# Reordered PSUM ring plan for the mLSTM heads and the PEER query projections, with matching engine loops and explicit waits

A Trainium2 kernel in raw Bass, reviewed for correctness before it was run.

## The reference

~~~python
import jax
import jax.numpy as jnp
from jax import lax
import numpy as np
D_MODEL = 1024
BATCH = 1
SEQ = 512
DEPTH = 1
DEC_BATCH = 8
DEC_SEQ = 1
PAST_LEN = 4096
PAGE_SIZE = 128
HEAD_DIM = 64
W_MIX = D_MODEL
W_ATT = W_MIX // 2
W_MLSTM = W_MIX - W_ATT
H_ATT = W_ATT // HEAD_DIM
H_MLSTM = W_MLSTM // HEAD_DIM
DILATIONS = ((128, 1), (512, 4), (2048, 16))
MAX_WINDOW = 2048
ATT_BLOCK = 128
ROPE_THETA = 10000.0
CONV_W = 4
MLSTM_CHUNK = 64
PEER_HEADS = 8
PEER_NKEYS = 128
PEER_EXPERTS = PEER_NKEYS * PEER_NKEYS
PEER_DKEY = 256
PEER_TOPK = 16
PEER_BLOCK = 256
PROJ_SIZES = (W_ATT, W_ATT, W_ATT, 2 * W_MLSTM, W_MLSTM, 2 * H_MLSTM, W_MLSTM)
PROJ = sum(PROJ_SIZES)
EPS = 1e-6
NEG = -1e30
kernel_name = 'hymba_dilated_mlstm_peer_step'
def rms_norm(x, g):
    xf = x.astype(jnp.float32)
    y = xf * lax.rsqrt(jnp.mean(xf * xf, axis=-1, keepdims=True) + EPS)
    return (y * g.astype(jnp.float32)).astype(x.dtype)
def rope(x, pos):
    half = HEAD_DIM // 2
    inv = ROPE_THETA ** (-jnp.arange(half, dtype=jnp.float32) / half)
    ang = pos.astype(jnp.float32)[:, None] * inv[None, :]
    cos = jnp.cos(ang)[None, :, None, :]
    sin = jnp.sin(ang)[None, :, None, :]
    xf = x.astype(jnp.float32)
    x1, x2 = xf[..., :half], xf[..., half:]
    return jnp.concatenate([x1 * cos - x2 * sin, x1 * sin + x2 * cos], axis=-1).astype(x.dtype)
def in_projection(x, norm_g, w_in):
    z = jnp.einsum('btd,dp->btp', rms_norm(x, norm_g), w_in)
    offs = [int(o) for o in np.cumsum((0,) + PROJ_SIZES)]
    return tuple(z[..., offs[i]:offs[i + 1]] for i in range(len(PROJ_SIZES)))
def attn_qkv(aq, ak, av, pos, qn_g, kn_g):
    B, T = aq.shape[:2]
    q = rope(rms_norm(aq.reshape(B, T, H_ATT, HEAD_DIM), qn_g), pos)
    k = rope(rms_norm(ak.reshape(B, T, H_ATT, HEAD_DIM), kn_g), pos)
    v = av.reshape(B, T, H_ATT, HEAD_DIM)
    return q, k, v
def dilated_branch_prompt(q, k, v, window, dilation):
    B, S, H, Dh = q.shape
    span = window // dilation
    L = S // dilation
    nb = -(-L // ATT_BLOCK)
    Lp = nb * ATT_BLOCK
    def to_blocks(t):
        t = t.reshape(B, L, dilation, H, Dh)
        t = jnp.pad(t, ((0, 0), (0, Lp - L), (0, 0), (0, 0), (0, 0)))
        return t.reshape(B, nb, ATT_BLOCK, dilation, H, Dh)
    def with_prev(t):
        prev = jnp.pad(t[:, :-1], ((0, 0), (1, 0), (0, 0), (0, 0), (0, 0), (0, 0)))
        return jnp.concatenate([prev, t], axis=2)
    qb = to_blocks(q)
    kb = with_prev(to_blocks(k))
    vb = with_prev(to_blocks(v))
    s = jnp.einsum('bnqrhd,bnkrhd->bnrhqk', qb, kb).astype(jnp.float32) * (HEAD_DIM ** -0.5)
    blk = jnp.arange(nb)[:, None]
    qi = blk * ATT_BLOCK + jnp.arange(ATT_BLOCK)[None, :]
    ki = (blk - 1) * ATT_BLOCK + jnp.arange(2 * ATT_BLOCK)[None, :]
    dist = qi[:, :, None] - ki[:, None, :]
    mask = (dist >= 0) & (dist <= span) & (ki[:, None, :] >= 0)
    s = jnp.where(mask[None, :, None, None], s, NEG)
    m = jnp.max(s, axis=-1, keepdims=True)
    p = jnp.exp(s - m)
    l = jnp.sum(p, axis=-1, keepdims=True)
    o = jnp.einsum('bnrhqk,bnkrhd->bnqrhd', p / l, vb.astype(jnp.float32))
    o = o.reshape(B, Lp, dilation, H, Dh)[:, :L].reshape(B, S, H, Dh)
    lse = (m + jnp.log(l))[..., 0]
    lse = jnp.transpose(lse, (0, 1, 4, 2, 3)).reshape(B, Lp, dilation, H)[:, :L].reshape(B, S, H)
    return o, lse
def dilated_branch_sample(q, k_all, v_all, base, window, dilation):
    span = window // dilation
    T = q.shape[1]
    qpos = PAST_LEN + jnp.arange(T)
    kpos = qpos[:, None] - dilation * jnp.arange(span + 1)[None, :]
    valid = kpos >= base
    idx = jnp.clip(kpos - base, 0, k_all.shape[1] - 1)
    kg = k_all[:, idx]
    vg = v_all[:, idx]
    s = jnp.einsum('bthd,btjhd->bthj', q, kg).astype(jnp.float32) * (HEAD_DIM ** -0.5)
    s = jnp.where(valid[None, :, None, :], s, NEG)
    m = jnp.max(s, axis=-1, keepdims=True)
    p = jnp.exp(s - m)
    l = jnp.sum(p, axis=-1, keepdims=True)
    o = jnp.einsum('bthj,btjhd->bthd', p / l, vg.astype(jnp.float32))
    return o, (m + jnp.log(l))[..., 0]
def merge_branches(outs, lses):
    w = jax.nn.softmax(jnp.stack(lses, axis=0), axis=0)
    return jnp.einsum('nbth,nbthd->bthd', w, jnp.stack(outs, axis=0))
def mlstm_scan(q, k, v, ig, lf, C0, n0, m0, chunk):
    B, T, H, Dh = q.shape
    nc = T // chunk
    def chunks(t):
        t = t.astype(jnp.float32)
        return jnp.moveaxis(t.reshape((B, nc, chunk) + t.shape[2:]), 1, 0)
    causal = jnp.tril(jnp.ones((chunk, chunk), dtype=bool))
    def step(carry, inp):
        C, n, m = carry
        qc, kc, vc, igc, lfc = inp
        b = jnp.cumsum(lfc, axis=1)
        log_d = b[:, :, None, :] - b[:, None, :, :] + igc[:, None, :, :]
        log_d = jnp.where(causal[None, :, :, None], log_d, NEG)
        m_inter = b + m[:, None, :]
        m_t = jnp.maximum(m_inter, jnp.max(log_d, axis=2))
        sd = jnp.einsum('bthd,bshd->btsh', qc, kc) * jnp.exp(log_d - m_t[:, :, None, :])
        scale_inter = jnp.exp(m_inter - m_t)
        num = scale_inter[..., None] * jnp.einsum('bhvk,bthk->bthv', C, qc) + jnp.einsum('btsh,bshv->bthv', sd, vc)
        den = scale_inter * jnp.einsum('bhk,bthk->bth', n, qc) + jnp.sum(sd, axis=2)
        h = num / jnp.maximum(jnp.abs(den), jnp.exp(-m_t))[..., None]
        m_new = m_t[:, -1]
        decay = jnp.exp(b[:, -1] + m - m_new)
        w_s = jnp.exp(b[:, -1:] - b + igc - m_new[:, None])
        C_new = decay[..., None, None] * C + jnp.einsum('bsh,bshv,bshk->bhvk', w_s, vc, kc)
        n_new = decay[..., None] * n + jnp.einsum('bsh,bshk->bhk', w_s, kc)
        return (C_new, n_new, m_new), h
    carry0 = (C0.astype(jnp.float32), n0.astype(jnp.float32), m0.astype(jnp.float32))
    (C, n, m), hs = lax.scan(step, carry0, (chunks(q), chunks(k), chunks(v), chunks(ig), chunks(lf)))
    h = jnp.moveaxis(hs, 0, 1).reshape(B, T, H, Dh)
    return h, C, n, m
def mlstm_mixer(mqk, mv, mg, mo, conv_buf, C0, n0, m0, conv_w, conv_b, b_gates, norm_g, chunk):
    B, T = mqk.shape[:2]
    xcat = jnp.concatenate([conv_buf.astype(mqk.dtype), mqk], axis=1)
    conv = conv_b + conv_w[0] * xcat[:, 0:T]
    for j in range(1, CONV_W):
        conv = conv + conv_w[j] * xcat[:, j:j + T]
    qk = jax.nn.silu(conv)
    q = qk[..., :W_MLSTM].reshape(B, T, H_MLSTM, HEAD_DIM)
    k = qk[..., W_MLSTM:].reshape(B, T, H_MLSTM, HEAD_DIM) * (HEAD_DIM ** -0.5)
    v = mv.reshape(B, T, H_MLSTM, HEAD_DIM)
    gates = mg.astype(jnp.float32) + b_gates.astype(jnp.float32)
    ig = gates[..., :H_MLSTM]
    lf = jax.nn.log_sigmoid(gates[..., H_MLSTM:])
    h, C, n, m = mlstm_scan(q, k, v, ig, lf, C0, n0, m0, chunk)
    h = rms_norm(h, norm_g.reshape(H_MLSTM, HEAD_DIM)).reshape(B, T, W_MLSTM)
    out = (jax.nn.sigmoid(mo.astype(jnp.float32)) * h).astype(mqk.dtype)
    return out, C, n, m, xcat[:, T:]
def peer_ffn(h, w_query, qnorm_g, subkeys, u, v):
    B, T, D = h.shape
    n = B * T
    nblk = -(-n // PEER_BLOCK)
    hb_all = jnp.pad(h.reshape(n, D), ((0, nblk * PEER_BLOCK - n), (0, 0))).reshape(nblk, PEER_BLOCK, D)
    half = PEER_DKEY // 2
    def block(hb):
        q = rms_norm(jnp.einsum('td,dq->tq', hb, w_query).reshape(PEER_BLOCK, PEER_HEADS, PEER_DKEY), qnorm_g)
        s1 = jnp.einsum('thc,hnc->thn', q[..., :half], subkeys[:, 0]).astype(jnp.float32)
        s2 = jnp.einsum('thc,hnc->thn', q[..., half:], subkeys[:, 1]).astype(jnp.float32)
        v1, i1 = lax.top_k(s1, PEER_TOPK)
        v2, i2 = lax.top_k(s2, PEER_TOPK)
        cand = (v1[..., :, None] + v2[..., None, :]).reshape(PEER_BLOCK, PEER_HEADS, PEER_TOPK * PEER_TOPK)
        sc, ci = lax.top_k(cand, PEER_TOPK)
        e = (jnp.take_along_axis(i1, ci // PEER_TOPK, axis=-1) * PEER_NKEYS
             + jnp.take_along_axis(i2, ci % PEER_TOPK, axis=-1))
        g = jax.nn.softmax(sc, axis=-1).reshape(PEER_BLOCK, PEER_HEADS * PEER_TOPK)
        e = e.reshape(PEER_BLOCK, PEER_HEADS * PEER_TOPK)
        a = jax.nn.gelu(jnp.einsum('td,ted->te', hb, u[e]).astype(jnp.float32), approximate=False)
        return jnp.einsum('te,ted->td', (g * a).astype(hb.dtype), v[e])
    out = lax.map(block, hb_all).reshape(nblk * PEER_BLOCK, D)[:n]
    return out.reshape(B, T, D)
def layer_output(x, att, mh, w_out, norm2_g, w_query, qnorm_g, subkeys, u, v):
    B, T = x.shape[:2]
    mix = jnp.concatenate([att.reshape(B, T, W_ATT).astype(x.dtype), mh], axis=-1)
    x = x + jnp.einsum('btm,md->btd', mix, w_out)
    return x + peer_ffn(rms_norm(x, norm2_g), w_query, qnorm_g, subkeys, u, v)
def setup_inputs(seed: int = 0) -> dict:
    key = jax.random.key(seed)
    ks = jax.random.split(key, 24)
    f32 = jnp.float32
    def nrm(k, shape, scale):
        return scale * jax.random.normal(k, shape, f32)
    wb = min(MAX_WINDOW, PAST_LEN)
    forget_bias = jnp.linspace(3.0, 6.0, H_MLSTM, dtype=f32)
    b_gates = jnp.concatenate([nrm(ks[8], (DEPTH, H_MLSTM), 0.1),
                               forget_bias[None, :] + nrm(ks[9], (DEPTH, H_MLSTM), 0.1)], axis=-1)
    return {
        'x_prompt': nrm(ks[0], (BATCH, SEQ, D_MODEL), 1.0),
        'x_sample': nrm(ks[1], (DEC_BATCH, DEC_SEQ, D_MODEL), 1.0),
        'cache_attn_k': nrm(ks[2], (DEPTH, DEC_BATCH, wb, H_ATT, HEAD_DIM), 1.0),
        'cache_attn_v': nrm(ks[3], (DEPTH, DEC_BATCH, wb, H_ATT, HEAD_DIM), 1.0),
        'state_mlstm_C': nrm(ks[4], (DEPTH, DEC_BATCH, H_MLSTM, HEAD_DIM, HEAD_DIM), 0.1),
        'state_mlstm_n': nrm(ks[5], (DEPTH, DEC_BATCH, H_MLSTM, HEAD_DIM), 0.1),
        'state_mlstm_m': nrm(ks[6], (DEPTH, DEC_BATCH, H_MLSTM), 0.5),
        'state_mlstm_conv': nrm(ks[7], (DEPTH, DEC_BATCH, CONV_W - 1, 2 * W_MLSTM), 1.0),
        'norm1_g': 1.0 + nrm(ks[10], (DEPTH, D_MODEL), 0.02),
        'w_in': nrm(ks[11], (DEPTH, D_MODEL, PROJ), D_MODEL ** -0.5),
        'att_qnorm_g': 1.0 + nrm(ks[12], (DEPTH, HEAD_DIM), 0.02),
        'att_knorm_g': 1.0 + nrm(ks[13], (DEPTH, HEAD_DIM), 0.02),
        'b_gates': b_gates,
        'mlstm_conv_w': nrm(ks[14], (DEPTH, CONV_W, 2 * W_MLSTM), CONV_W ** -0.5),
        'mlstm_conv_b': nrm(ks[15], (DEPTH, 2 * W_MLSTM), 0.02),
        'mlstm_norm_g': 1.0 + nrm(ks[16], (DEPTH, W_MLSTM), 0.02),
        'w_out': nrm(ks[17], (DEPTH, W_MIX, D_MODEL), W_MIX ** -0.5),
        'norm2_g': 1.0 + nrm(ks[18], (DEPTH, D_MODEL), 0.02),
        'peer_w_query': nrm(ks[19], (DEPTH, D_MODEL, PEER_HEADS * PEER_DKEY), D_MODEL ** -0.5),
        'peer_qnorm_g': 1.0 + nrm(ks[20], (DEPTH, PEER_DKEY), 0.02),
        'peer_subkeys': nrm(ks[21], (DEPTH, PEER_HEADS, 2, PEER_NKEYS, PEER_DKEY // 2), (PEER_DKEY // 2) ** -0.5),
        'peer_u': nrm(ks[22], (DEPTH, PEER_EXPERTS, D_MODEL), D_MODEL ** -0.5),
        'peer_v': nrm(ks[23], (DEPTH, PEER_EXPERTS, D_MODEL), PEER_HEADS ** -0.5),
    }
def reference(x_prompt, x_sample, cache_attn_k, cache_attn_v, state_mlstm_C, state_mlstm_n, state_mlstm_m,
              state_mlstm_conv, norm1_g, w_in, att_qnorm_g, att_knorm_g, b_gates, mlstm_conv_w, mlstm_conv_b,
              mlstm_norm_g, w_out, norm2_g, peer_w_query, peer_qnorm_g, peer_subkeys, peer_u, peer_v):
    B, S = x_prompt.shape[:2]
    DB, DS = x_sample.shape[:2]
    wb_prompt = min(MAX_WINDOW, S)
    base = PAST_LEN - cache_attn_k.shape[2]
    pos_p = jnp.arange(S, dtype=jnp.int32)
    pos_s = PAST_LEN + jnp.arange(DS, dtype=jnp.int32)
    chunk_p = min(MLSTM_CHUNK, S)
    dt = x_prompt.dtype
    xp, xs = x_prompt, x_sample
    kp_l, vp_l, ks_l, vs_l = [], [], [], []
    cp_l, n_p_l, mp_l, bp_l = [], [], [], []
    cs_l, n_s_l, ms_l, bs_l = [], [], [], []
    for li in range(DEPTH):
        pw = (peer_w_query[li], peer_qnorm_g[li], peer_subkeys[li], peer_u[li], peer_v[li])
        mw = (mlstm_conv_w[li], mlstm_conv_b[li], b_gates[li], mlstm_norm_g[li])
        aq, ak, av, mqk, mv, mg, mo = in_projection(xp, norm1_g[li], w_in[li])
        q, k, v = attn_qkv(aq, ak, av, pos_p, att_qnorm_g[li], att_knorm_g[li])
        res = [dilated_branch_prompt(q, k, v, w, d) for (w, d) in DILATIONS]
        att = merge_branches([r[0] for r in res], [r[1] for r in res])
        zC = jnp.zeros((B, H_MLSTM, HEAD_DIM, HEAD_DIM), dt)
        zn = jnp.zeros((B, H_MLSTM, HEAD_DIM), dt)
        zm = jnp.zeros((B, H_MLSTM), dt)
        zconv = jnp.zeros((B, CONV_W - 1, 2 * W_MLSTM), dt)
        mh, C, n, m, cb = mlstm_mixer(mqk, mv, mg, mo, zconv, zC, zn, zm, *mw, chunk_p)
        xp = layer_output(xp, att, mh, w_out[li], norm2_g[li], *pw)
        kp_l.append(k[:, S - wb_prompt:])
        vp_l.append(v[:, S - wb_prompt:])
        cp_l.append(C.astype(dt))
        n_p_l.append(n.astype(dt))
        mp_l.append(m.astype(dt))
        bp_l.append(cb)
        aq, ak, av, mqk, mv, mg, mo = in_projection(xs, norm1_g[li], w_in[li])
        q, k, v = attn_qkv(aq, ak, av, pos_s, att_qnorm_g[li], att_knorm_g[li])
        k_all = jnp.concatenate([cache_attn_k[li].astype(k.dtype), k], axis=1)
        v_all = jnp.concatenate([cache_attn_v[li].astype(v.dtype), v], axis=1)
        res = [dilated_branch_sample(q, k_all, v_all, base, w, d) for (w, d) in DILATIONS]
        att = merge_branches([r[0] for r in res], [r[1] for r in res])
        mh, C, n, m, cb = mlstm_mixer(mqk, mv, mg, mo, state_mlstm_conv[li], state_mlstm_C[li],
                                      state_mlstm_n[li], state_mlstm_m[li], *mw, DS)
        xs = layer_output(xs, att, mh, w_out[li], norm2_g[li], *pw)
        ks_l.append(k)
        vs_l.append(v)
        cs_l.append(C.astype(dt))
        n_s_l.append(n.astype(dt))
        ms_l.append(m.astype(dt))
        bs_l.append(cb)
    new_k_prompt = jnp.stack(kp_l)
    new_v_prompt = jnp.stack(vp_l)
    new_k_sample = jnp.stack(ks_l)
    new_v_sample = jnp.stack(vs_l)
    new_C_prompt = jnp.stack(cp_l)
    new_n_prompt = jnp.stack(n_p_l)
    new_m_prompt = jnp.stack(mp_l)
    new_conv_prompt = jnp.stack(bp_l)
    new_C_sample = jnp.stack(cs_l)
    new_n_sample = jnp.stack(n_s_l)
    new_m_sample = jnp.stack(ms_l)
    new_conv_sample = jnp.stack(bs_l)
    return (xp, xs, new_k_prompt, new_v_prompt, new_k_sample, new_v_sample,
            new_C_prompt, new_n_prompt, new_m_prompt, new_conv_prompt,
            new_C_sample, new_n_sample, new_m_sample, new_conv_sample)
_drawn_inputs = setup_inputs
def setup_inputs(seed=0):
    import zlib
    import numpy as np
    out = dict(_drawn_inputs(seed))
    spreads = {}
    factors = {'att_qnorm_g': 7.507,
     'att_knorm_g': 2.824,
     'mlstm_norm_g': 2.905,
     'norm2_g': 3.147,
     'peer_qnorm_g': 3.573}
    for name, (base, spread) in spreads.items():
        noise = np.random.default_rng([zlib.crc32(name.encode()), seed]).standard_normal(out[name].shape)
        drawn = base * np.exp(spread * noise) if base else spread * noise
        out[name] = jnp.asarray(drawn.astype(out[name].dtype))
    for name, factor in factors.items():
        out[name] = (out[name] * factor).astype(out[name].dtype)
    return out
~~~

## The kernel before

This version passed the check below.

Parts that the change does not touch are left out, as marked.

~~~python
import math
import concourse.bass as bass
from concourse import mybir
F32 = mybir.dt.float32
BF16 = mybir.dt.bfloat16
U32 = mybir.dt.uint32
ALU = mybir.AluOpType
ACT = mybir.ActivationFunctionType
AX = mybir.AxisListType
P = 128
D = 1024
KT = D // P
SEQ = 512
DB = 8
NT = SEQ + DB
HALF = NT // 2
NPT = SEQ // P
NTT = NPT + 1
H = 8
DH = 64
WID = H * DH
CW = 4
TOPK = 16
NKEYS = 128
EPS = 1e-6
NEG = -1e30
LOWEST = -3.0e38
NCACHE = 2048
DIL = ((128, 1), (512, 4), (2048, 16))
GC = 4
NG = NKEYS // GC
TB = 40
NBLK = NT // TB
QUADS = TB // 4
PAIRS = QUADS // 2
RING = 5
C_IDENT, C_IOTA, C_MASK, C_CAUSAL, C_COS, C_SIN, C_SEL, C_SELH, C_COL, C_END = 0, 128, 256, 768, 896, 1056, 1216, 1224, 1232, 1296
P_G1, P_G2, P_GQN, P_CW, P_CB, P_GQ, P_GK, P_GM, P_BG8, P_M0, P_N0, P_END = (
    0, 8, 16, 18, 50, 58, 122, 186, 698, 700, 701, 768)
WGROUPS = ["mqk0", "mqk1", "q", "k", "v", "mv", "mo", "wo0", "wo1", "wq0", "wq1", "wq2", "wq3"]
def rows(i):
    return P if i < NPT else DB
def psum_plan():
    u = [("n1", f) for f in range(2)]
    u += [(g, f) for g in ("gi", "gf") for f in range(2)]
    u += [("mqk", c, f) for c in range(8) for f in range(2)]
    u += [(g, i) for g in ("q", "k", "v") for i in range(NTT)]
    u += [("mv", NPT), ("sq",), ("sk",)]
    for i in range(NPT):
        u += [("qb", b) for b in (2 * i, 2 * i + 1)] + [("mv", i)]
    u += [("mo", 0), ("sS",), ("mo", 1), ("sP",)] + [("mo", i) for i in range(2, NTT)]
    u += [(g, i) for i in range(NPT) for g in ("qT", "kT")]
    att = [(i, h) for i in range(NPT) for h in range(H)]
    u += [("S", *att[0]), ("S", *att[1])]
    for n, (i, h) in enumerate(att):
        if n + 2 < len(att):
            u += [("S", *att[n + 2])]
        u += [("PT", i, h)]
    u += [("aT",)] + [("kt", i) for i in range(NPT)]
    for h in range(-1, H):
        if h + 1 < H:
            u += [("nM", h + 1)] + [("ST", h + 1, j) for j in range(NPT)]
        if h >= 0:
            u += [("num", h), ("C", h)]
    u += [("mA", i) for i in range(NTT)] + [("mM", i) for i in range(NTT)]
    u += [("wo", m, f) for m in range(8) for f in range(2)]
    u += [("n2", f) for f in range(2)]
    for h in range(H):
        u += [("wq", m, f) for m in (2 * h, 2 * h + 1) for f in range(2)]
        u += [("sc", h, i) for i in range(NPT)]
    u += [("sc", H, NPT)] + [("tb", i) for i in range(NTT)]
    return {key: n for n, key in enumerate(u)}
def trunk_and_peer(nc, I, O):
    sem = nc.alloc_semaphore
    place = psum_plan()
    full = [sem(f"psum_full{k}") for k in range(RING)]
    free = [sem(f"psum_free{k}") for k in range(RING)]
    pa = nc.alloc_psum_tensor("psum", [P, 8, 512], F32)
    bank = [pa[:, k, :] for k in range(RING)]
    acc = [pa[:, RING + k, :] for k in range(2)]
    dacc = pa[:, 7, :]
    def bank_of(key):
        return bank[place[key] % RING]
    def claim(eng, key):
        n = place[key]
        if n >= RING:
            eng.wait_ge(free[n % RING], n // RING)
        return bank[n % RING]
    def made(ins, key):
        ins.then_inc(full[place[key] % RING], 1)
    def arrived(eng, key):
        n = place[key]
        eng.wait_ge(full[n % RING], n // RING + 1)
        return bank[n % RING]
    def release(ins, key):
        ins.then_inc(free[place[key] % RING], 1)
# ... lines 97 to 100 left out
    def put(name, shape, dt, off):
        return nc.alloc_sbuf_tensor_at(name, shape, dt, offset=off)
    HT = KT * NT * 4
    a0 = base
# ... lines 105 to 146 left out
    SS = put("SS", [64, 385], F32, C0 + 14336)
# ... lines 148 to 174 left out
    OJ = [0, 512, 896, 1152]
# ... lines 176 to 194 left out
    CI = [put(f"CI{b}", [P, TOPK], U32, E0 + 768 + 64 * b) for b in range(2)]
# ... lines 196 to 202 left out
    SC = put("SC", [P, NTT, P], F32, E0 + 7744)
# ... lines 204 to 249 left out
    d_qk = nc.dram_tensor("d_qk", (2, DB, WID), F32).ap()
    d_v = nc.dram_tensor("d_v", (DB, WID), F32).ap()
    d_g = nc.dram_tensor("d_g", (2, DB, H), F32).ap()
    d_new = nc.dram_tensor("d_new", (DB, H), F32).ap()
    d_h = nc.dram_tensor("d_h", (P, 32), F32).ap()
    d_gate = nc.dram_tensor("d_gate", (NBLK, P, NKEYS, TB), F32).ap()
# ... lines 256 to 283 left out
    CONV_OUT, KP_OUT, VP_OUT, MS_OUT, CP_OUT, SML_IN = 3 * 16, (NPT + 1) * 16, (NPT + 1) * 16, 3 * 16, 2 * 16, 9 * 16
# ... lines 285 to 320 left out
    ATT = [(i, h) for i in range(NPT) for h in range(H)]
    UNITS = [(h, i, P) for h in range(H) for i in range(NPT)] + [(H, NPT, DB * H)]
    TILE = [(P, H * TOPK)] * NPT + [(DB * H, TOPK)]
    LASTS = {"mqk0": ("mqk", 3, 1), "mqk1": ("mqk", 7, 1), "wo0": ("wo", 3, 1), "wo1": ("wo", 7, 1)}
# ... lines 325 to 337 left out
    with nc.allow_non_contiguous_dma(reason="a few hundred small elements of the decode batch"), block as blk:
# ... lines 339 to 420 left out
        def _(pool):
# ... lines 422 to 467 left out
                pool.dma_start(O["kp"][i], zk[:, i, :]).then_inc(kp_out, 16)
            pool.dma_start(O["ks"], zk[0:DB, NPT, :]).then_inc(kp_out, 16)
            pool.wait_ge(scr_h, 16)
            pool.wait_ge(v_used, DB)
            pool.dma_start(hraw[0:DB, NPT, :], d_h.rearrange("(b x) v -> b x v", b=DB)).then_inc(h4_in, 16)
            for h in range(H):
                emptied(pool, ("C", h))
            pool.dma_start(O["Cp"].rearrange("h v k -> v h k"), Cst[0:DH, :, :]).then_inc(Cp_out, 16)
            pool.dma_start(O["np"], Cst[DH:DH + 1, :, :]).then_inc(Cp_out, 16)
            arrived(pool, ("wo", 7, 1))
            pool.memset(qz[:, :, :, :], 0.0)
            pool.memset(qzsq[:, :, :, :], 0.0).then_inc(qz_zero, 1)
            for s, v in ((m_out, 16), (vp_out, VP_OUT), (kp_out, KP_OUT), (Cp_out, CP_OUT), (ms_out, MS_OUT)):
                pool.wait_ge(s, v)
            for u, (h, i, r) in enumerate(UNITS):
                P4 = lambda x: x.then_inc(pool_o, 1)
                pool.wait_ge(one_hot, u + 1)
                P4(pool.tensor_copy(ixf[0:r, :, :], ixs[u % 4][0:r, :, :]))
                pool.wait_ge(pool_o, 5 * u + 1)
                P4(pool.tensor_tensor(picked[0:r], eq[u % 2][0:r], ixf[0:r, :, :].unsqueeze(3).to_broadcast(
                    [r, 2, TOPK, TOPK]), ALU.mult))
                for n, (src, dst) in enumerate(((picked, fold8), (fold8, fold4), (fold4, fold2))):
                    w = 8 >> n
                    pool.wait_ge(pool_o, 5 * u + 2 + n)
                    P4(pool.tensor_tensor(dst[0:r], src[0:r, :, 0:w, :], src[0:r, :, w:2 * w, :], ALU.add))
                pool.wait_ge(pool_o, 5 * u + 5)
                pool.tensor_tensor(idx[0:r, i, :, (h % H) * TOPK:(h % H + 1) * TOPK], fold2[0:r, :, 0, :],
                                   fold2[0:r, :, 1, :], ALU.add).then_inc(looked, 1)
                pool.wait_ge(looked, u + 1)
            first = Group(0, 0)
            for g in (first, first.plus(1)):
                for s in range(4):
                    pool.wait_ge(uhi_done, g.n * 4 + s + 1)
                    pool.tensor_tensor(u_lo[g.b][:, 2 * s:2 * s + 2, :], u_raw[g.b][:, 2 * s:2 * s + 2, :],
                                       u_hi[g.b][:, 2 * s:2 * s + 2, :], ALU.subtract).then_inc(ulo_done, 1)
            for s in range(4):
                pool.wait_ge(vhi_done, s + 1)
                pool.tensor_tensor(v_lo[0][:, s, :], v_raw[0][:, s, :], v_hi[0][:, s, :], ALU.subtract
                                   ).then_inc(vlo_done, 1)
        @blk.scalar
        def _(act):
            A = act.activation
            def copy(key, dst, src):
                release(A(dst, src, ACT.Copy), key)
            for c in range(8):
                for f in range(2):
# ... lines 514 to 518 left out
            A(lfm[:, :], lfm[:, :], ACT.Ln, bias=1.0).then_inc(ln_done, 1)
            for g, dst in (("q", zq), ("k", zk)):
                for i in range(NTT):
                    bk = arrived(act, (g, i))
                    copy((g, i), dst[0:rows(i), i, :], bk[0:rows(i), :])
            for c in range(8):
                act.wait_ge(conv_done, c + 1)
# ... lines 526 to 552 left out
            for i in range(NPT):
                for g, dst in (("qT", qT), ("kT", kT)):
                    bk = arrived(act, (g, i))
                    copy((g, i), dst[:, :, i * P:(i + 1) * P], bk[:, :].rearrange("p (c t) -> p c t", c=4))
            for n, (i, h) in enumerate(ATT):
                act.wait_ge(att_scored, n + 1)
                if n >= 3:
                    arrived(act, ("PT", *ATT[n - 3]))
                if h == 0 and i >= 2:
                    act.wait_ge(att_out, i - 1)
                A(Pb[n % 3][:, 0:(i + 1) * P], Sb[n % 3][:, 0:(i + 1) * P], ACT.Exp,
                  bias=st[:, 315 + n % 3:316 + n % 3],
# ... lines 565 to 572 left out
            def decay(h):
                b = h % 2
                bk = arrived(act, ("nM", h))
                act.wait_ge(ml_diag, h + 1)
                if h >= 2:
                    act.wait_ge(ml_wk, NPT * (h - 1))
                for j in range(NPT - 1):
                    ins = A(Dm[b][:, OJ[j] + P:OJ[j] + (NPT - j) * P], bk[:, (j + 1) * P:SEQ], ACT.Exp,
                            bias=st[:, 48 + j * H + h:49 + j * H + h])
                    if j == NPT - 2:
                        release(ins, ("nM", h))
                for j in range(NPT):
                    ins = A(Dm[b][:, OJ[j]:OJ[j] + P], dm[:, j, :], ACT.Exp,
                            bias=st[:, 48 + j * H + h:49 + j * H + h])
                ins.then_inc(ml_exp, 1)
            emptied(act, ("aT",))
            act.wait_ge(att_out, NPT)
            decay(0)
            for h in range(H):
# ... lines 592 to 599 left out
            for i in range(NTT):
                r = rows(i)
                bk = arrived(act, ("mM", i))
                copy(("mM", i), mixT[:, 4:8, i * P:i * P + r],
                     bk[:, 0:4 * r].rearrange("p (c t) -> p c t", c=4))
            def queries(h, a):
                if h >= 2:
                    arrived(act, ("sc", h - 2, NPT - 1))
                m, gain = 2 * h + a, par[:, P_GQN + a:P_GQN + a + 1]
                for f in range(2):
                    bk = arrived(act, ("wq", m, f))
                    A(qg[h % 2][:, a, f * HALF:(f + 1) * HALF], bk[:, 0:HALF], ACT.Identity, scale=gain)
                    if f == 1:
                        A(qz[:, a, h, h:64:H], bk[:, HALF - DB:HALF], ACT.Identity, scale=gain)
                        A(qzsq[:, a, h, h:64:H], bk[:, HALF - DB:HALF], ACT.Square)
                    release(A(qsq[h % 2][:, a, f * HALF:(f + 1) * HALF], bk[:, 0:HALF], ACT.Square), ("wq", m, f))
            def scores_out(u):
                h, i, r = UNITS[u]
                bk = arrived(act, ("sc", h, i))
                if u >= 3:
                    act.wait_ge(s_used, u - 2)
                col = i * H + h % H
                A(nv[0:r, col:col + 1], bk[0:r, 256:257], ACT.Copy)
                release(A(Ssb[u % 3][0:r, :, :], bk[0:r, 0:256].rearrange("p (a n) -> p a n", a=2), ACT.Copy),
                        ("sc", h, i))
            act.wait_ge(qz_zero, 1)
            for h in range(H):
                for a in range(2):
                    queries(h, a)
                for i in range(NPT):
                    scores_out(h * NPT + i)
            scores_out(H * NPT)
            for i in range(NTT):
                r, n = TILE[i]
                act.wait_ge(g_sub, i + 1)
                A(gt[0:r, i, 0:n], gt[0:r, i, 0:n], ACT.Exp).then_inc(g_exp, 1)
            def evacuate(n, b, i):
                wait_pos(act, g_stored[b], 16 * i)
                for q in range(QUADS):
                    act.wait_ge(gl_mm, n * QUADS + q + 1)
                    A(stage[b][:, :, 4 * q:4 * q + 4],
                      gbank[q % 5][:, :].rearrange("p (t e) -> p e t", t=4), ACT.Copy).then_inc(gl_ev, 1)
            def u_high(g):
                act.wait_ge(u_in[g.b], (g.i + 1) * 16)
# ... lines 644 to 678 left out
        def _(v):
            do = Ordered(v, dve)
            tt, ts, stt = v.tensor_tensor, v.tensor_scalar, v.scalar_tensor_tensor
            def inv_sqrt(y, x, t):
                do(ts(t.bitcast(U32), x.bitcast(U32), 1, None, ALU.logical_shift_right))
                do(ts(y.bitcast(U32), t.bitcast(U32), -1.0, float(0x5F3759DF), ALU.mult, ALU.add))
                for _ in range(3):
                    do(tt(t, y, y, ALU.mult))
                    do(stt(t, t, -0.5, x, ALU.mult, ALU.mult))
                    do(stt(y, t, 1.5, y, ALU.add, ALU.mult))
            def head_stat(src, tmp, i):
                r = rows(i)
                do(tt(tmp[0:r, :], src, src, ALU.mult))
                do(v.tensor_reduce(nv[0:r, i * H:(i + 1) * H], tmp[0:r, :].rearrange("p (h d) -> p h d", h=H),
                                   AX.X, ALU.add))
# ... lines 694 to 710 left out
            for k in range(KT):
                stt(hT[:, k, :], xT[:, k, :], par[:, P_G1 + k:P_G1 + k + 1], rstd[:, :], ALU.mult, ALU.mult
                    ).then_inc(h_done, 1)
            for n, (g, dst) in enumerate((("gi", ig), ("gf", fx))):
                for f in range(2):
                    bk = arrived(v, (g, f))
                    do.release(ts(dst[:, f * HALF:(f + 1) * HALF], bk[0:H, 0:HALF],
                                  par[0:H, P_BG8 + n:P_BG8 + n + 1], None, ALU.add), (g, f))
            do(stt(ax[:, :], fx[:, :], -1.0, fx[:, :], ALU.mult, ALU.max), ax_done)
# ... lines 720 to 728 left out
            for j in range(CW - 1):
                do(tt(convt[:, :, j, :], cst[:, :, j, :],
                      par[:, P_CW:P_CW + 32].rearrange("p (c w) -> p c w", w=4)[:, :, j:j + 1].to_broadcast([P, KT, DB]),
                      ALU.mult))
            for c in range(KT):
                for f in range(2):
                    emptied(v, ("mqk", c, f))
                w = lambda j: par[:, P_CW + 4 * c + j:P_CW + 4 * c + j + 1]
                do(ts(qkT[:, c, :], mqkT[:, c, :], w(3), par[:, P_CB + c:P_CB + c + 1], ALU.mult, ALU.add))
                for j in range(CW - 1):
# ... lines 739 to 775 left out
            for b in range(DB):
                bk = arrived(v, ("qb", b))
                keys = cache_arrived(v, b)
                do.release(tt(kprod[:, :, :], keys[:, :, :],
                              bk[:, :].unsqueeze(1).to_broadcast([P, 3, WID]), ALU.mult), ("qb", b))
                do(v.tensor_reduce(sSc[:, :, b, :], kprod[:, :, :].rearrange("p g (h d) -> p g h d", h=H),
                                   AX.X, ALU.add), k_used)
# ... lines 783 to 790 left out
            q_, k_, v_ = sml[:, 0:64], sml[:, 64:128], sml[:, 128:160]
            col = lambda n: sml[:, n:n + 1]
            n0 = par[:, P_N0:P_N0 + DH]
            do(tt(col(162), col(161), par[:, P_M0:P_M0 + 1], ALU.add))
# ... lines 795 to 798 left out
            scale, gain, floor = col(166), col(167), col(168)
            bc_k = lambda x: x.unsqueeze(1).to_broadcast([P, 32, DH])
            do(v.tensor_tensor_reduce(sml[:, 330:394], q_, k_, 1.0, 0.0, ALU.mult, ALU.add, col(234)))
            do(v.tensor_tensor_reduce(sml[:, 330:394], q_, n0, 1.0, 0.0, ALU.mult, ALU.add, col(235)))
# ... lines 803 to 822 left out
            do(ts(Cs[:, :, :], Cs[:, :, :], scale, None, ALU.mult))
            do(tt(Ct[:, :, :], v_.unsqueeze(2).to_broadcast([P, 32, DH]), bc_k(k_), ALU.mult))
            do(stt(Cs[:, :, :], Ct[:, :, :], gain, Cs[:, :, :], ALU.mult, ALU.add), ms_C)
            v.wait_ge(ms_out, MS_OUT)
# ... lines 827 to 838 left out
            def divide(i):
# ... lines 840 to 842 left out
                do(tt(atok[:, i, :].rearrange("p (h d) -> p h d", h=H),
                      acc[i % 2][:, :].rearrange("p (h d) -> p h d", h=H),
                      st[:, 36:44].unsqueeze(2).to_broadcast([P, H, DH]), ALU.mult), att_out)
            def weigh_values(b):
                values = cache_arrived(v, DB + b)[:, :, :].rearrange("p g (h d) -> p g h d", h=H)
                probs = PTs[:, :].rearrange("p (g b h) -> p g b h", g=3, b=DB)[:, :, b, :]
                tt(values, values, probs.unsqueeze(3).to_broadcast([P, 3, H, DH]), ALU.mult).then_inc(v_weighted, 1)
            for n in range(2):
                row_max(n)
                minus_row_max(n)
            weigh_values(0)
            for n, (i, h) in enumerate(ATT):
# ... lines 855 to 866 left out
                if n == 3 * DB + 1:
                    v.wait_ge(v_used, DB)
                    new3 = zv[0:DB, NPT, :].rearrange("p (h d) -> p h d", h=H)
                    do(tt(dtok.rearrange("p (h d) -> p h d", h=H), new3,
                          Pd[:, :].unsqueeze(2).to_broadcast([DB, H, DH]), ALU.mult))
                    do(tt(dtok, dtok, dacc[0:DB, :], ALU.add), d_summed)
                if h == 1 and i >= 1:
                    divide(i - 1)
                if i == 1 and h < NTT:
                    emptied(v, ("mo", h))
                    gate = sgo[0:rows(h), h, :]
                    do(tt(gate, gate, par[0:rows(h), P_GM:P_GM + WID], ALU.mult))
            divide(NPT - 1)
            v.wait_ge(conv_out, CONV_OUT)
            def diagonal(h):
                bk = arrived(v, ("nM", h))
                if h >= 1:
                    v.wait_ge(ml_exp, h)
                do(tt(dm[:, :, :], bk[:, :].rearrange("p (j t) -> p j t", j=NPT),
                      causal.unsqueeze(1).to_broadcast([P, NPT, P]), ALU.add), ml_diag)
            diagonal(0)
            for h in range(H):
                b = h % 2
                v.wait_ge(ml_exp, h + 1)
                if h >= 2:
                    arrived(v, ("num", h - 2))
                    arrived(v, ("C", h - 2))
                for j in range(NPT):
                    w = (NPT - j) * P
                    bk = arrived(v, ("ST", h, j))
                    do.release(tt(sdm[b][:, OJ[j]:OJ[j] + w], bk[:, 0:w], Dm[b][:, OJ[j]:OJ[j] + w], ALU.mult),
                               ("ST", h, j))
                for j in range(NPT):
                    last = OJ[j] + (NPT - j) * P - 1
                    if h == 0:
                        emptied(v, ("kt", j))
                    do(ts(wk[b][:, j, :], ktok[:, j, h * DH:(h + 1) * DH], Dm[b][:, last:last + 1], None, ALU.mult),
                       ml_wk)
                if h + 1 < H:
                    diagonal(h + 1)
                bk = arrived(v, ("num", h))
                num = bk[:, 0:4 * (DH + 1)].rearrange("p (i d) -> p i d", i=NPT)
                den = st[:, 112:116]
                do(v.tensor_copy(den, num[:, :, DH]))
                do(stt(den, den, -1.0, den, ALU.mult, ALU.max))
                do(tt(den, den, st[:, 80 + h:112:H], ALU.max))
                do(v.reciprocal(den, den))
                hh = hraw[:, 0:NPT, h * DH:(h + 1) * DH]
                do.release(tt(hh, num[:, :, 0:DH], den.unsqueeze(2).to_broadcast([P, NPT, DH]), ALU.mult), ("num", h))
                do(tt(ht[:, 0:NPT * DH].rearrange("p (i d) -> p i d", i=NPT), hh, hh, ALU.mult))
                do(v.tensor_reduce(nv[:, h:NPT * H:H], ht[:, 0:NPT * DH].rearrange("p (i d) -> p i d", i=NPT),
                                   AX.X, ALU.add))
            v.wait_ge(h4_in, 16)
            head_stat(hraw[0:DB, NPT, :], ht, NPT)
            inv_rms(DH)
            for i in range(NTT):
                r = rows(i)
                h3 = hraw[0:r, i, :].rearrange("p (h d) -> p h d", h=H)
                tt(h3, h3, ny[0:r, i * H:(i + 1) * H].unsqueeze(2).to_broadcast([r, H, DH]), ALU.mult
                   ).then_inc(ml_normed, 1)
            for i in range(NTT):
# ... lines 928 to 930 left out
            for m in range(KT):
                for f in range(2):
                    t = slice(f * HALF, (f + 1) * HALF)
                    bk = arrived(v, ("wo", m, f))
                    do.release(tt(xT[:, m, t], xT[:, m, t], bk[:, 0:HALF], ALU.add), ("wo", m, f))
# ... lines 936 to 951 left out
            for k in range(KT):
                v.wait_ge(hhi_done, k + 1)
                tt(h_lo[:, k, :], hT[:, k, :], h_hi[:, k, :], ALU.subtract).then_inc(hs_done, 1)
            v.wait_ge(Cp_out, CP_OUT)
            at = {}
# ... lines 957 to 959 left out
            def after(name):
                v.wait_ge(rank_steps, at[name])
            do(v.tensor_copy(ranks16[:, :, :], iota[:, 0:TOPK].unsqueeze(2).to_broadcast([P, TOPK, TOPK])))
            def picks_of(tensor, u):
                h, i, r = UNITS[u]
                return tensor[0:r, i, (h % H) * TOPK:(h % H + 1) * TOPK]
            def first8(u, a):
                r = UNITS[u][2]
                step(("first", u, a), v.max(vals[u % 2][0:r, a, 0:8], Ssb[u % 3][0:r, a, :]))
            def index8(u, a):
                r = UNITS[u][2]
                after(("first", u, a))
                step(("index", u, a), v.max_index(ixs[u % 4][0:r, a, 0:8], vals[u % 2][0:r, a, 0:8],
                                                  Ssb[u % 3][0:r, a, :]))
            def strike8(u, a):
                r = UNITS[u][2]
                ins = v.match_replace(rest[0:r, a, :], vals[u % 2][0:r, a, 0:8], Ssb[u % 3][0:r, a, :], LOWEST)
                if a == 0:
                    step(("rest", u, a), ins)
                else:
                    ins.then_inc(s_used, 1)
            def second8(u, a):
                r = UNITS[u][2]
                if a == 0:
                    after(("rest", u, a))
                else:
                    v.wait_ge(s_used, u + 1)
                step(("second", u, a), v.max(vals[u % 2][0:r, a, 8:16], rest[0:r, a, :]))
            def index16(u, a):
                r = UNITS[u][2]
                after(("second", u, a))
                step(("index2", u, a), v.max_index(ixs[u % 4][0:r, a, 8:16], vals[u % 2][0:r, a, 8:16],
                                                   rest[0:r, a, :]))
            def sums(u):
                r = UNITS[u][2]
                after(("second", u, 1))
                step(("sums", u), tt(cand[0:r, :, :], vals[u % 2][0:r, 0, :].unsqueeze(2).to_broadcast([r, TOPK, TOPK]),
                                     vals[u % 2][0:r, 1, :].unsqueeze(1).to_broadcast([r, TOPK, TOPK]), ALU.add))
            def flat(u):
                return cand[0:UNITS[u][2], :, :].rearrange("p a b -> p (a b)")
            def sum_first8(u):
                after(("sums", u))
# ... lines 1002 to 1023 left out
            def rank_rows(u):
# ... lines 1025 to 1028 left out
                tt(eq[u % 2][0:r, :, :, :], abf[0:r, :, :].unsqueeze(2).to_broadcast([r, 2, TOPK, TOPK]),
                   ranks16[0:r, :, :].unsqueeze(1).to_broadcast([r, 2, TOPK, TOPK]), ALU.is_equal).then_inc(one_hot, 1)
            for u in range(len(UNITS) + 2):
                a, c, d = u < len(UNITS), 0 <= u - 1 < len(UNITS), 0 <= u - 2
# ... lines 1033 to 1170 left out
        def _(pe):
            def product(dst, pairs, key=None, each=None):
                for n, (l, r) in enumerate(pairs):
                    if each:
# ... lines 1175 to 1178 left out
                return mm
            def turn(dst, src, n):
                return pe.transpose(dst, src, ident[0:n, 0:n])
            halves = [slice(0, HALF), slice(HALF, NT)]
            pe.wait_ge(ones_set, 1)
            pe.wait_ge(const_in, 32)
# ... lines 1185 to 1251 left out
            def scores(i, h):
                bk = claim(pe, ("S", i, h))
                ps = slice(64 * (h % 2), 64 * (h % 2) + 64)
                product(bk[:, 0:(i + 1) * P], [(qT[ps, h // 2, i * P:(i + 1) * P], kT[ps, h // 2, 0:(i + 1) * P])],
                        ("S", i, h))
            def values(n):
                i, h = ATT[n]
                emptied(pe, ("PT", i, h))
                if h == 0 and i >= 2:
                    pe.wait_ge(att_out, i - 1)
                product(acc[i % 2][:, h * DH:(h + 1) * DH],
                        [(PTb[n % 3][:, j, :], zv[:, j, h * DH:(h + 1) * DH]) for j in range(i + 1)]
# ... lines 1264 to 1278 left out
            values(len(ATT) - 1)
            pe.wait_ge(enm_done, 1)
            bk = claim(pe, ("aT",))
            for n, src in enumerate((arow, enm)):
                for i in range(NPT):
                    mm = turn(bk[:, n * 32 + i * H:n * 32 + (i + 1) * H], src[:, i * P:(i + 1) * P], H)
            made(mm, ("aT",))
            for i in range(NPT):
                bk = claim(pe, ("kt", i))
                for c in range(4):
                    mm = turn(bk[:, c * P:(c + 1) * P], qkT[:, 4 + c, i * P:(i + 1) * P], P)
                made(mm, ("kt", i))
            def minus_max(h):
                bk = claim(pe, ("nM", h))
                product(bk[:, :], [(sel[:, h, :], nrow[:, 0:SEQ])], ("nM", h))
            def key_scores(h):
                ps = slice(64 * (h % 2), 64 * (h % 2) + 64)
                for j in range(NPT):
                    w = (NPT - j) * P
                    bk = claim(pe, ("ST", h, j))
                    product(bk[:, 0:w], [(qkT[ps, 4 + h // 2, j * P:(j + 1) * P], qkT[ps, h // 2, j * P:SEQ])],
                            ("ST", h, j))
            minus_max(0)
            key_scores(0)
            for h in range(H):
                b = h % 2
                if h + 1 < H:
                    minus_max(h + 1)
                    key_scores(h + 1)
                bk = claim(pe, ("num", h))
                for j in range(NPT):
                    emptied(pe, ("ST", h, j))
                if h == 0:
                    for i in range(NPT):
                        emptied(pe, ("mv", i))
                for i in range(NPT):
                    mm = product(bk[:, i * (DH + 1):(i + 1) * (DH + 1)],
                                 [(sdm[b][:, OJ[j] + (i - j) * P:OJ[j] + (i - j + 1) * P], mv1[:, j, h, :])
                                  for j in range(i + 1)])
                made(mm, ("num", h))
                bk = claim(pe, ("C", h))
                pe.wait_ge(ml_wk, NPT * (h + 1))
                product(bk[0:DH + 1, 0:DH], [(mv1[:, j, h, :], wk[b][:, j, :]) for j in range(NPT)], ("C", h))
            for i in range(NTT):
                r = rows(i)
                bk = claim(pe, ("mA", i))
                src = atok[:, i, :] if i < NPT else dtok
                for c in range(4):
                    mm = turn(bk[:, c * r:(c + 1) * r], src[:, c * P:(c + 1) * P], r)
                made(mm, ("mA", i))
            for i in range(NTT):
                r = rows(i)
                bk = claim(pe, ("mM", i))
                pe.wait_ge(ml_norm, i + 1)
                for c in range(4):
                    mm = turn(bk[:, c * r:(c + 1) * r], hraw[0:r, i, c * P:(c + 1) * P], r)
                made(mm, ("mM", i))
            for i in range(NTT):
                emptied(pe, ("mA", i))
# ... lines 1338 to 1342 left out
                    bk = claim(pe, ("wo", m, f))
                    product(bk[:, 0:HALF], [(w[:, k, (m % 4) * P:(m % 4 + 1) * P], mixT[:, k, halves[f]])
                                            for k in range(KT)], ("wo", m, f))
            for f in range(2):
                bk = claim(pe, ("n2", f))
                product(bk[:, 0:HALF], [(ones[:, :], sqT[:, k, halves[f]]) for k in range(KT)], ("n2", f), sq2_done)
            pe.wait_ge(sk_in, 16)
            def query(h, a):
                m = 2 * h + a
                w = weights_arrived(pe, f"wq{m // 4}")
                for f in range(2):
                    bk = claim(pe, ("wq", m, f))
                    product(bk[:, 0:HALF], [(w[:, k, (m % 4) * P:(m % 4 + 1) * P], hT[:, k, halves[f]])
                                            for k in range(KT)], ("wq", m, f), h2_done)
            for h in range(H):
                for a in range(2):
                    query(h, a)
                for m in (2 * h, 2 * h + 1):
                    for f in range(2):
                        emptied(pe, ("wq", m, f))
                for i in range(NPT):
                    t = slice(i * P, (i + 1) * P)
                    bk = claim(pe, ("sc", h, i))
                    for a in range(2):
                        product(bk[:, a * P:(a + 1) * P], [(qg[h % 2][:, a, t], skT[:, 2 * h + a, :])])
                    product(bk[:, 256:257], [(qsq[h % 2][:, a, t], ones[:, 0:1]) for a in range(2)], ("sc", h, i))
            bk = claim(pe, ("sc", H, NPT))
            for a in range(2):
                product(bk[0:64, a * P:(a + 1) * P], [(qz[:, a, h, :], skT[:, 2 * h + a, :]) for h in range(H)])
            product(bk[0:64, 256:257], [(qzsq[:, a, h, :], ones[:, 0:1]) for a in range(2) for h in range(H)],
                    ("sc", H, NPT))
            pe.wait_ge(looked, len(UNITS))
            for i in range(NTT):
                bk = claim(pe, ("tb", i))
                pe.wait_ge(tb_done, i + 1)
                if i < NPT:
                    for n, src in enumerate((idx[:, i, 0, :], idx[:, i, 1, :], gt[:, i, :])):
                        mm = turn(bk[:, n * P:(n + 1) * P], src, P)
                    made(mm, ("tb", i))
                else:
                    for n in range(3):
                        mm = product(bk[:, n * DB:(n + 1) * DB], [(byrow[:, n, :], seld)])
# ... lines 1385 to 1415 left out
                pe.wait_ge(wlo_done, g.n * GC + GC)
                for m in range(KT):
                    wait_pos(pe, b_added, g.n * KT + m - 1)
                    for c in range(GC):
                        for n, (w, x) in enumerate(((v_hi, w_hi), (v_hi, w_lo), (v_lo, w_hi))):
                            for f in range(2):
                                mm = pe.matmul(bbank[m % 2][:, f, 0:HALF], w[b][:, c, m * P:(m + 1) * P],
                                               x[b][:, c, halves[f]], start=(c == 0 and n == 0),
                                               stop=(c == GC - 1 and n == 2))
                    mm.then_inc(b_made, 1)
            def pe_step(g, last):
                if not (last and g.b == 1):
                    up(g.plus(1))
                down(g)
            pe.wait_ge(gl_ev, NBLK * QUADS)
            up(Group(0, 0))
            groups(pe, pe_step)
def constants():
    import numpy as np
    c = np.zeros((P, C_END), np.float32)
    c[:, C_IDENT:C_IDENT + P] = np.eye(P)
    c[:, C_IOTA:C_IOTA + P] = np.arange(P)
    p = np.arange(P)[:, None]
    dist = 384 + p - np.arange(SEQ)[None, :]
    count = sum(((dist >= 0) & (dist <= w) & (dist % d == 0)).astype(np.int64) for w, d in DIL)
    c[:, C_MASK:C_MASK + SEQ] = np.where(count > 0, np.log(np.maximum(count, 1)), NEG)
    c[:, C_CAUSAL:C_CAUSAL + P] = np.where(np.arange(P)[None, :] >= p, 0.0, NEG)
    inv = (10000.0 ** (-np.arange(32) / 32.0)).astype(np.float32)
    pos = np.full(P * NTT, 4096, np.float32)
    pos[:SEQ] = np.arange(SEQ)
    ang = (pos[:, None] * inv[None, :]).astype(np.float32)
# ... lines 1447 to 1453 left out
    for h in range(H):
        sel[h, h, :] = 1.0
    return c, sel
def kernel(x_prompt, x_sample, cache_attn_k, cache_attn_v, state_mlstm_C, state_mlstm_n, state_mlstm_m,
           state_mlstm_conv, norm1_g, w_in, att_qnorm_g, att_knorm_g, b_gates, mlstm_conv_w, mlstm_conv_b,
# ... lines 1459 to 1463 left out
    A = np.ascontiguousarray
    def by_part(w):
        w = np.asarray(w)
        return w.reshape(-1, P, w.shape[-1]).transpose(1, 0, 2)
    x_all = np.concatenate([np.asarray(x_prompt).reshape(SEQ, D), np.asarray(x_sample).reshape(DB, D)])
    w = np.asarray(w_in)[0]
    at = dict(q=0, k=WID, v=2 * WID, mqk0=3 * WID, mqk1=4 * WID, mv=5 * WID, mo=6 * WID + 16)
    wo, wq = np.asarray(w_out)[0], np.asarray(peer_w_query)[0]
    groups = []
    for g in WGROUPS:
        if g in at:
            groups.append(w[:, at[g]:at[g] + 512])
        else:
            src = wo if g[:2] == "wo" else wq
            n = int(g[2:])
            groups.append(src[:, n * 512:(n + 1) * 512])
    const, sel = constants()
    par = np.zeros((P, P_END), np.float32)
# ... lines 1482 to 1512 left out
    I = {n: nc.dram_tensor(f"in_{n}", a.shape, mb.dt.from_np(a.dtype), kind="ExternalInput").ap() for n, a in ins.items()}
    O = {n: nc.dram_tensor(f"out_{n}", s, F32, kind="ExternalOutput").ap() for n, s in outs.items()}
# ... lines 1515 to 1517 left out
    y = o["yT"].transpose(2, 1, 0).reshape(NT, D)
    return (
        A(y[:SEQ]).reshape(1, SEQ, D), A(y[SEQ:]).reshape(DB, 1, D),
        o["kp"].reshape(1, 1, SEQ, H, DH), o["vp"].reshape(1, 1, SEQ, H, DH),
# ... lines 1522 to 1528 left out
~~~

## The change

The mLSTM phase now computes each head's key scores in that head's own trip, while the row-max broadcast and diagonal decay of the next head are issued one trip ahead, so ScalarE's exponentials overlap VectorE's multiplies. The PEER query projections are skewed by half a head through `queries_before`, so from head 1 on the next head's first query half is already made before the current head's sub-key scores. `psum_plan` is rewritten to the same order so that the five-bank ring stays consistent. Explicit waits on `att_out`, `d_summed` and `hs_done` state TensorE's dependencies, and a small lambda on GpSimd is written out.

~~~diff
--- before.py
+++ after.py
@@ -39,8 +39,12 @@
     0, 8, 16, 18, 50, 58, 122, 186, 698, 700, 701, 768)
 WGROUPS = ["mqk0", "mqk1", "q", "k", "v", "mv", "mo", "wo0", "wo1", "wq0", "wq1", "wq2", "wq3"]
 def rows(i):
     return P if i < NPT else DB
+def queries_before(h):
+    if h == 0:
+        return [(0, 0), (0, 1)]
+    return ([(1, 0)] if h == 1 else []) + [(h, 1)] + ([(h + 1, 0)] if h + 1 < H else [])
 def psum_plan():
     u = [("n1", f) for f in range(2)]
     u += [(g, f) for g in ("gi", "gf") for f in range(2)]
     u += [("mqk", c, f) for c in range(8) for f in range(2)]
@@ -56,18 +60,18 @@
         if n + 2 < len(att):
             u += [("S", *att[n + 2])]
         u += [("PT", i, h)]
     u += [("aT",)] + [("kt", i) for i in range(NPT)]
-    for h in range(-1, H):
+    u += [("nM", 0)]
+    for h in range(H):
         if h + 1 < H:
-            u += [("nM", h + 1)] + [("ST", h + 1, j) for j in range(NPT)]
-        if h >= 0:
-            u += [("num", h), ("C", h)]
+            u += [("nM", h + 1)]
+        u += [("ST", h, j) for j in range(NPT)] + [("num", h), ("C", h)]
     u += [("mA", i) for i in range(NTT)] + [("mM", i) for i in range(NTT)]
     u += [("wo", m, f) for m in range(8) for f in range(2)]
     u += [("n2", f) for f in range(2)]
     for h in range(H):
-        u += [("wq", m, f) for m in (2 * h, 2 * h + 1) for f in range(2)]
+        u += [("wq", 2 * g + a, f) for g, a in queries_before(h) for f in range(2)]
         u += [("sc", h, i) for i in range(NPT)]
     u += [("sc", H, NPT)] + [("tb", i) for i in range(NTT)]
     return {key: n for n, key in enumerate(u)}
 def trunk_and_peer(nc, I, O):
@@ -479,18 +483,18 @@
             pool.memset(qzsq[:, :, :, :], 0.0).then_inc(qz_zero, 1)
             for s, v in ((m_out, 16), (vp_out, VP_OUT), (kp_out, KP_OUT), (Cp_out, CP_OUT), (ms_out, MS_OUT)):
                 pool.wait_ge(s, v)
             for u, (h, i, r) in enumerate(UNITS):
-                P4 = lambda x: x.then_inc(pool_o, 1)
                 pool.wait_ge(one_hot, u + 1)
-                P4(pool.tensor_copy(ixf[0:r, :, :], ixs[u % 4][0:r, :, :]))
+                pool.tensor_copy(ixf[0:r, :, :], ixs[u % 4][0:r, :, :]).then_inc(pool_o, 1)
                 pool.wait_ge(pool_o, 5 * u + 1)
-                P4(pool.tensor_tensor(picked[0:r], eq[u % 2][0:r], ixf[0:r, :, :].unsqueeze(3).to_broadcast(
-                    [r, 2, TOPK, TOPK]), ALU.mult))
+                pool.tensor_tensor(picked[0:r], eq[u % 2][0:r], ixf[0:r, :, :].unsqueeze(3).to_broadcast(
+                    [r, 2, TOPK, TOPK]), ALU.mult).then_inc(pool_o, 1)
                 for n, (src, dst) in enumerate(((picked, fold8), (fold8, fold4), (fold4, fold2))):
                     w = 8 >> n
                     pool.wait_ge(pool_o, 5 * u + 2 + n)
-                    P4(pool.tensor_tensor(dst[0:r], src[0:r, :, 0:w, :], src[0:r, :, w:2 * w, :], ALU.add))
+                    pool.tensor_tensor(dst[0:r], src[0:r, :, 0:w, :], src[0:r, :, w:2 * w, :], ALU.add
+                                       ).then_inc(pool_o, 1)
                 pool.wait_ge(pool_o, 5 * u + 5)
                 pool.tensor_tensor(idx[0:r, i, :, (h % H) * TOPK:(h % H + 1) * TOPK], fold2[0:r, :, 0, :],
                                    fold2[0:r, :, 1, :], ALU.add).then_inc(looked, 1)
                 pool.wait_ge(looked, u + 1)
@@ -623,10 +627,10 @@
                 release(A(Ssb[u % 3][0:r, :, :], bk[0:r, 0:256].rearrange("p (a n) -> p a n", a=2), ACT.Copy),
                         ("sc", h, i))
             act.wait_ge(qz_zero, 1)
             for h in range(H):
-                for a in range(2):
-                    queries(h, a)
+                for g, a in queries_before(h):
+                    queries(g, a)
                 for i in range(NPT):
                     scores_out(h * NPT + i)
             scores_out(H * NPT)
             for i in range(NTT):
@@ -886,8 +890,10 @@
                       causal.unsqueeze(1).to_broadcast([P, NPT, P]), ALU.add), ml_diag)
             diagonal(0)
             for h in range(H):
                 b = h % 2
+                if h + 1 < H:
+                    diagonal(h + 1)
                 v.wait_ge(ml_exp, h + 1)
                 if h >= 2:
                     arrived(v, ("num", h - 2))
                     arrived(v, ("C", h - 2))
@@ -901,10 +907,8 @@
                     if h == 0:
                         emptied(v, ("kt", j))
                     do(ts(wk[b][:, j, :], ktok[:, j, h * DH:(h + 1) * DH], Dm[b][:, last:last + 1], None, ALU.mult),
                        ml_wk)
-                if h + 1 < H:
-                    diagonal(h + 1)
                 bk = arrived(v, ("num", h))
                 num = bk[:, 0:4 * (DH + 1)].rearrange("p (i d) -> p i d", i=NPT)
                 den = st[:, 112:116]
                 do(v.tensor_copy(den, num[:, :, DH]))
@@ -1290,22 +1294,19 @@
                 made(mm, ("kt", i))
             def minus_max(h):
                 bk = claim(pe, ("nM", h))
                 product(bk[:, :], [(sel[:, h, :], nrow[:, 0:SEQ])], ("nM", h))
-            def key_scores(h):
-                ps = slice(64 * (h % 2), 64 * (h % 2) + 64)
+            minus_max(0)
+            for h in range(H):
+                b = h % 2
+                if h + 1 < H:
+                    minus_max(h + 1)
+                ps = slice(64 * b, 64 * b + 64)
                 for j in range(NPT):
                     w = (NPT - j) * P
                     bk = claim(pe, ("ST", h, j))
                     product(bk[:, 0:w], [(qkT[ps, 4 + h // 2, j * P:(j + 1) * P], qkT[ps, h // 2, j * P:SEQ])],
                             ("ST", h, j))
-            minus_max(0)
-            key_scores(0)
-            for h in range(H):
-                b = h % 2
-                if h + 1 < H:
-                    minus_max(h + 1)
-                    key_scores(h + 1)
                 bk = claim(pe, ("num", h))
                 for j in range(NPT):
                     emptied(pe, ("ST", h, j))
                 if h == 0:
@@ -1318,8 +1319,10 @@
                 made(mm, ("num", h))
                 bk = claim(pe, ("C", h))
                 pe.wait_ge(ml_wk, NPT * (h + 1))
                 product(bk[0:DH + 1, 0:DH], [(mv1[:, j, h, :], wk[b][:, j, :]) for j in range(NPT)], ("C", h))
+            pe.wait_ge(att_out, NPT)
+            pe.wait_ge(d_summed, 1)
             for i in range(NTT):
                 r = rows(i)
                 bk = claim(pe, ("mA", i))
                 src = atok[:, i, :] if i < NPT else dtok
@@ -1354,10 +1357,10 @@
                     bk = claim(pe, ("wq", m, f))
                     product(bk[:, 0:HALF], [(w[:, k, (m % 4) * P:(m % 4 + 1) * P], hT[:, k, halves[f]])
                                             for k in range(KT)], ("wq", m, f), h2_done)
             for h in range(H):
-                for a in range(2):
-                    query(h, a)
+                for g, a in queries_before(h):
+                    query(g, a)
                 for m in (2 * h, 2 * h + 1):
                     for f in range(2):
                         emptied(pe, ("wq", m, f))
                 for i in range(NPT):
@@ -1427,8 +1430,9 @@
                 if not (last and g.b == 1):
                     up(g.plus(1))
                 down(g)
             pe.wait_ge(gl_ev, NBLK * QUADS)
+            pe.wait_ge(hs_done, KT)
             up(Group(0, 0))
             groups(pe, pe_step)
 def constants():
     import numpy as np
~~~

## The check

The check is the build for the chip, then a run in the instruction-level simulator with its race detector on. The run must end, and the outputs must be finite and agree with the reference within bounds. The ways it can end:

A. it passes
B. a data race: two accesses to the same memory (SBUF, PSUM or DRAM) that nothing orders, a PSUM bank conflict among them
C. a semaphore race: a wait that different increments can meet, or an increment or clear that is not ordered with a wait and can change what the wait sees
D. deadlock or hang: instructions wait on each other for ever, whether the build finds the cycle, the simulator stops, or the run times out
E. NaN or inf turns up in an output or on the way
F. wrong values: finite, but they differ from the reference by more than the check allows
G. a read of memory that was never written or still holds another tile's data, or an access out of bounds
H. the build refuses the kernel: no space, an operand or instruction that the hardware rules do not allow, or a check of the builder such as low-precision accumulation
I. the chip stops the program with an error

## The review, before the run

**Ring order, mLSTM.** The ring is correct only if `psum_plan` lists units in TensorE's order.
- The plan is `nM 0`, then per head `nM h+1`, `ST h 0..3`, `num h`, `C h`.
- TensorE runs `minus_max(0)`, then `minus_max(h + 1)`, four ST products, num and C. The two agree.
- The phase still has 8+32+16 = 56 units, so later places do not move.

**Ring deadlock, mLSTM.** Let `nM h+1` sit at p. Then ST h is p+1..p+4, num h is p+5 and C h is p+6.
- `num h` takes the bank of `nM h+1`, which `decay(h+1)` frees. That needs `ml_diag` h+2 and `ml_wk` 4h.
- VectorE now issues `diagonal(h + 1)` at the top of trip h. It needs only `nM h+1` and `ml_exp` h+1, and `decay(h)` gives the latter. `ml_wk` 4h was reached in trip h-1.
- `C h` reuses `ST h 0`, and `nM h+2` reuses `ST h 1`. `ST h+1 2` reuses `num h`, and `ST h+1 3` reuses `C h`. Each is released without needing the unit that waits for it.
- At the start, `nM 0` takes aT's bank, `nM 1` and `ST 0 0..2` take kt 0..3, and `ST 0 3` takes `nM 0`, which `decay(0)` frees.
- At the end, `num 7` reuses `C 6` and `C 7` reuses `ST 7 0`.

ScalarE's head loop is omitted. The old plan also placed `num h` five after `nM h+1`, so the passing version already needed `decay(h+1)` ahead of the C h copy. The old `diagonal(1)` came after `emptied(v, ("kt", j))`, so the kt copies must precede `decay(1)`.

**dm (single buffer).** VectorE writes it in `diagonal(h+1)` after `v.wait_ge(ml_exp, h)` with the argument h+1, when `decay(h)` has read it. ScalarE reads it after `ml_diag`. Safe.

**Dm, sdm, wk (two buffers).** `decay(h+1)` waits for `ml_wk` 4h, which covers the last reader of that half. VectorE still waits for `ml_exp` h+1 before the ST multiplies, and for `num h-2` and `C h-2` before it overwrites sdm and wk. `decay(1)` can start earlier than before. It still follows `nM 1`, which follows all the attention matmuls on TensorE, and no DMA wait stood between `diagonal(0)` and the old `diagonal(1)`.

**nM banks.** VectorE's read precedes ScalarE's through `ml_diag`, and the release is on ScalarE's last read of the bank. There is no bank collision.

**Queries.** `queries_before` gives (0,0),(0,1) | (1,0),(1,1),(2,0) | (2,1),(3,0) | … | (6,1),(7,0) | (7,1). That is 2+3+5·2+1 = 16 halves, each once, with m in the old order, so the weight groups are used in the same sequence. Plan, TensorE and ScalarE share the list, so production and release stay FIFO.

**qg, qsq reuse.** Query (h+1,0) overwrites the half that `sc h-1` read. `arrived(act, ("sc", h - 2, NPT - 1))`, called with h+1, waits for exactly that unit, and TensorE made it before. For example, (2,0) waits for `sc 0 3`, already issued. The first write to `qg[1]` still follows `scores_out(3)`. `sc h` still waits for both its query halves through `emptied(pe, ("wq", m, f))`. The qz writes precede the release of their f=1 unit.

**Added waits.**
- `att_out` reaches NPT: `divide(0..2)` inside the loop and `divide(NPT - 1)`.
- `d_summed` gets its one increment at n = 25.
- `hs_done` gets KT increments from the h_lo loop.

All come earlier in VectorE's program and none depends on the waiting TensorE code.

**GpSimd.** The counts stay five `pool_o` increments per unit.

**Scoping.** `w` and `ps` now live in TensorE's outer function. `scores`, `query` and `down` bind their own, and the wo loop uses w as a weight tile and must set it after the mLSTM loop, as before.

**Numerics.** The operands and accumulation order of every product are unchanged.

Least trusted: the `num h` / `nM h+1` bank sharing, because it rests on ScalarE lines not shown. The old plan forces the order needed.

Chances: A 0.90, B 0.03, C 0.01, D 0.03, E 0.005, F 0.01, G 0.005, H 0.005, I 0.005.

Forecast: A

## The result

The version passed the check.

## Which parts matter

Each of these was run through the same check:

- the change without its part at lines 69 to 488 (from `u += [("wq", m, f) for m in (2 * h, 2 * h + 1) for f in range(2)]`) of the kernel before: deadlocked ("DeadlockException: Deadlock detected! / simulate(): machine quiescent with 15 timeline(s) still parked — deadlock: /   core 0 I-1385: parked on SemWait { wait: SyncWait { sync_type: semaphore, id: 102, ant_name: Some("psum_full2"), wait_mode: sem_ge_imm, wait_value: Some(48), wait_reg: None }, receive_overhead_ns: 8 }")
- the change without its part at lines 1322 to 1431 (from `for i in range(NTT):`) of the kernel before: deadlocked ("DeadlockException: Deadlock detected! / simulate(): machine quiescent with 33 timeline(s) still parked — deadlock: /   core 0 I-1382: parked on SemWait { wait: SyncWait { sync_type: semaphore, id: 102, ant_name: Some("psum_full2"), wait_mode: sem_ge_imm, wait_value: Some(47), wait_reg: None }, receive_overhead_ns: 8 }")

## Why

**What the runs decide.** The query skew lives in three places: the plan, TensorE's loop and ScalarE's loop. Each of two runs leaves one place in the old order, and both deadlock.

Counting `psum_plan` up to the queries gives 67 units through `kT`, 64 for `S` and `PT`, 5 for `aT` and `kt`, 56 for the mLSTM, 10 for `mA` and `mM`, 16 for `wo` and 2 for `n2`. The first `wq` unit is therefore place 220.

**Old plan, new engine loops.**
- The old plan puts `("sc", 1, 0)` at 232, `("wq", 4, 0)` at 236 and `("wq", 4, 1)` at 237.
- In trip h=1 TensorE runs `query(2, 0)` first and the `sc 1` products later.
- Its claim of 237 waits for `free[2]` to reach 47. The 47th release on bank 2 belongs to place 232, which TensorE has yet to make, so TensorE waits for its own later work.
- ScalarE has taken 236 and sits in `queries(2, 0)` at f=1, waiting for `psum_full2` to reach 237 // 5 + 1 = 48. That is the parked wait printed.

**New plan and ScalarE, old TensorE loop.**
- The new plan puts `("wq", 4, 0)` at 232 and `sc 1` at 234 to 237.
- TensorE skips 232 and 233 and claims the `sc 1` units. Its claim of 237 needs the release of 232, a unit that TensorE makes only in trip h=2.
- ScalarE waits for 232, that is `psum_full2` at 47, as printed.

The full change avoids both because all three places use `queries_before`. Claims then run in place order, and the claim of place n waits for the release of n-5, a unit made before.

**qg and qsq.** For h from 1 to 6, query (h+1, 0) now writes its buffer half one trip early. `arrived(act, ("sc", h - 2, NPT - 1))` counts from the query's own head. For (2, 0) it waits for `sc 0 3` at place 227, made before 232. A rule tied to the loop trip would have been off by one head (not run).

**mLSTM order.** Plan and TensorE both list `nM h+1`, `ST h 0..3`, `num h`, `C h`.
- `num h` takes the bank of `nM h+1`, which ScalarE frees in `decay(h+1)`.
- `decay(h+1)` waits at `act.wait_ge(ml_diag, h + 1)`, with its own argument one higher, for `diagonal(h+1)`. VectorE now issues that before the `ST h` multiplies.
- `dm` is a single buffer. `v.wait_ge(ml_exp, h)` inside `diagonal` keeps it from being overwritten before the previous decay has read it.
- `Dm` and `wk` alternate. `act.wait_ge(ml_wk, NPT * (h - 1))` protects `Dm`, and the waits for `num h-2` and `C h-2` protect `sdm` and `wk`.
- Leaving `diagonal(h + 1)` in its old place is not run. Ring order alone does not show that it would fail, since the old place also preceded VectorE's wait for `num h`.

**Not settled.** No run leaves out the mLSTM reorder alone. The second run also dropped the waits on `att_out`, `d_summed` and `hs_done`, but its deadlock is explained without them, so it does not show that they are needed. The first run also restored the GpSimd lambda, whose five increments per unit are the same in both forms.

## On a chip

The pass shows no gain in overlap or speed; nothing printed measures that. The PSUM page of the Trainium skill says two engines on one bank and quadrant at the same time raise an error on the chip rather than stall, so on hardware the `nM` banks rest on the code's `ml_diag` increment, attached to VectorE's read, and on the release attached to ScalarE's last read.

## The review in hindsight

The forecast was right. For the queries the deciding step was "Plan, TensorE and ScalarE share the list, so production and release stay FIFO", and the two left-out runs confirm that the plan and TensorE must be part of this agreement; ScalarE's part was not left out in any run. The `qg` step, with (2,0) worked out against `sc 0 3`, was also right.

One real weakness is where the numbers went. The review worked the ring through for the mLSTM and named `num h` / `nM h+1` as the place of least trust, while it did not count a single ring place for the queries. Starting the count at place 220 would have shown how tight that area is: place 237 needs the release of 232, so one engine or the plan in the old order stops the kernel in trip h=1 (for ScalarE alone this follows from the count and was not run). The mLSTM argument itself was not tested by a separate run.

## What to carry to other kernels

When a ring of banks is numbered by a plan, a reorder must be checked against the plan, the producer and the consumer together; leaving either the plan or the producer in the old order deadlocked here. Compute place, bank and wait value for the first units whose order differs, and check that no claim waits for the release of a unit the same engine makes later. One shared order function, used in all three places, keeps the orders alike; the consumer's other waits and the waits on reused buffers still have to be checked.
